# A change to a kernel

A Trainium2 kernel in raw Bass. Each change is traced through the code before it is run; then its result is given, and at the end why.

## The inputs

From the reference program:

~~~python
D_MODEL = 2048
BATCH = 1
SEQ = 256
DEPTH = 2
N_A = DEPTH // 2
N_B = DEPTH - N_A
SSM_WIDTH = D_MODEL
SSM_GROUP = 16
SSM_GROUPS = SSM_WIDTH // SSM_GROUP
SSM_STATE = 64
N_HEADS = 16
N_KV = 4
HPG = N_HEADS // N_KV
HEAD_DIM = D_MODEL // N_HEADS
ATT_WIDTH = N_HEADS * HEAD_DIM
N_BRANCH = 3
CMP_LEN = 32
CMP_STRIDE = 16
SEL_LEN = 64
SEL_TOPK = 16
WINDOW = 512
WIN_QBLOCK = 128
SEL_QCHUNK = 32
SEL_BONUS = 1e3
NEG = -1e30
EPS = 1e-6
DEPTH_2 = 1
GDN_HEADS = 8
GDN_HEAD_DIM = 128
GDN_WIDTH = GDN_HEADS * GDN_HEAD_DIM
GDN_CONV = 4
GDN_CHUNK = 64
MOBA_HEADS = 8
MOBA_HEAD_DIM = 128
MOBA_WIDTH = MOBA_HEADS * MOBA_HEAD_DIM
MOBA_BLOCK = 256
MOBA_TOPK = 3
MOBA_Q_CHUNK = 16
REL_BUCKETS = 32
REL_MAX_DIST = 2048
D_FF = ((8 * D_MODEL // 3 + 255) // 256) * 256
PROJ_SPLITS = (GDN_WIDTH,) * 4 + (GDN_HEADS,) * 2 + (MOBA_WIDTH,) * 3 + (D_MODEL,) * 2
D_PROJ = sum(PROJ_SPLITS)
RMS_EPS = 1e-6
NEG_INF = -1e30
_drawn_inputs = setup_inputs
def setup_inputs(seed=0):
    out = dict(first_inputs(seed))
    for name, value in second_inputs(seed + 1).items():
        if name != "x":
            out[name + "_2"] = value
    return out
def setup_inputs(seed=0):
    import zlib
    import numpy as np
    out = dict(_drawn_inputs(seed))
    spreads = {}
    factors = {'norm_g': 8.0,
     'mod_b': 8.0,
     'ssm_lam_re': 8.0,
     'ssm_b_glu': 8.0,
     'kv_norm_g': 8.0,
     'kv_mod_b': 8.0,
     'cmp_pe': 8.0,
     'cmp_b1': 8.0,
     'cmp_b2': 26.499,
     'q_norm_w_2': 6.084,
     'k_norm_w_2': 5.703}
    for name, (base, spread) in spreads.items():
        noise = np.random.default_rng([zlib.crc32(name.encode()), seed]).standard_normal(out[name].shape)
        drawn = base * np.exp(spread * noise) if base else spread * noise
        out[name] = __import__('jax').numpy.asarray(drawn.astype(out[name].dtype))
    for name, factor in factors.items():
        out[name] = (out[name] * factor).astype(out[name].dtype)
    return out
~~~

## The kernel

This version passes the check below. Parts that the changes do not touch are left out, as marked.

~~~python
import math
from contextlib import ExitStack
import numpy as np
import concourse.bass as bass
import concourse.mybir as mybir
F32 = mybir.dt.float32
ALU = mybir.AluOpType
ACT = mybir.ActivationFunctionType
AX_X = mybir.AxisListType.X
ds = bass.ds
P = 128
T = 256
TT = T // P
D = 2048
KD = D // P
QUARTER = KD // 4
RING = 4
SLOT_COLS = 256
SLOT = KD * SLOT_COLS
G, N, CG = 128, 64, 16
STILES = G * N // P
SBLOCKS = STILES // 4
# ... lines 23 to 32 left out
ROUND = 1.5 * 2.0 ** 23
TWO_PI = 2.0 * math.pi
TURN = float(np.nextafter(np.float32(TWO_PI), np.float32(0)))
TWO_PI_HI = 6.28125
TWO_PI_LO = TWO_PI - TWO_PI_HI
COLS = [("final_g", 16), ("mix_g", 16), ("ffn_g", 16), ("conv_w", 96), ("q_norm", 1), ("k_norm", 1), ("o_norm", 1),
        ("c", 16), ("norm_g", 32), ("mod_b", 128), ("kv_norm_g", 16), ("ssm_d", 16), ("b_glu", 16),
        ("cmp_b1", 2), ("cmp_b2", 2), ("pe", 64), ("lam_re", 64), ("lam_im", 64)]
COL = {}
for _name, _n in COLS:
    COL[_name] = (sum(n for _, n in COLS[:len(COL)]), _n)
NCOLS = sum(n for _, n in COLS)
CONSTS = [("ident", 128), ("causal", 256), ("cum", 128), ("same", 128), ("decay_neg", 128),
          ("strict", 64), ("cmp_neg", 30), ("cmp_one", 30), ("iota", 256)]
CON = {}
# ... lines 48 to 61 stand in the diff
MOD0 = 16
STEPS = 8
LATE = [("zc", 8), ("zs", 16), ("o", 8), ("gdn", 12), ("za", 4), ("qb", 4), ("kb", 4), ("vb", 4),
        ("ga", 8), ("gb", 4), ("gb2", 4), ("bra", 8), ("brb", 8), ("out2", 8)]
LRING = 3
LBASE = {n: sum(c for _, c in LATE[:k]) for k, (n, _) in enumerate(LATE)}
LCOUNT = dict(LATE)
LSLOTS = sum(c for _, c in LATE)
EARLY = sum(n for _, n in ORDER)
SPLIT = {"zc": range(8), "zs": range(16), "o": range(1, 8), "ga": range(1, 8), "gb": range(4), "gb2": range(4),
         "bra": range(1, 8), "brb": (1, 2, 3, 5, 6), "out2": range(1, 8)}
SPLITS = [(n, k) for n, _ in LATE if n in SPLIT for k in SPLIT[n]]
SPLIT_INDEX = {x: m for m, x in enumerate(SPLITS)}
ACTED = ("zc", "zs", "ga", "gb", "gb2")
ACT_BASE = {n: sum(len(SPLIT[m]) for m in ACTED[:k]) for k, n in enumerate(ACTED)}
TURNS = {n: 4 * k for k, n in enumerate(m for m in MIXED if m not in ROWS)}
def build(nc, t):
    ctx = ExitStack()
    with ctx:
        def sb(name, shape):
            return ctx.enter_context(nc.sbuf_tensor(name, shape, F32))
        def sem(name):
            return ctx.enter_context(nc.semaphore(name))
# ... lines 85 to 102 left out
        mod = sb("mod", [P, 128])
# ... lines 104 to 106 left out
        bank = [ctx.enter_context(nc.psum_tensor(f"bank{k}", [P, 512], F32)) for k in range(RING)]
# ... lines 108 to 112 left out
        def col(name, lo=0, n=None):
            o, m = COL[name]
            return cols[:, o + lo:o + lo + (m - lo if n is None else n)]
# ... lines 116 to 125 left out
        SH0, SC0, GT0, KSH, KSC, SH1, SC1, GT1 = (mod[:, 16 * k:16 * k + 16] for k in range(8))
# ... lines 127 to 131 left out
        products = sem("products")
# ... lines 133 to 138 left out
        cols_ready = sem("cols_ready")
# ... lines 140 to 149 left out
        def load(sp, n, r, src):
            dst, from_ = src
            wait_free(sp, n, r)
            sp.dma_start(dst(ring[:, n % RING, :]), from_).then_inc(weights_in[n % RING], 16)
        def stream(sp, name, src):
            steps(sp, name, lambda i, k: load(sp, BASE[name] + k, i, src(i, k)), COUNT[name])
        def mod0_slot(m):
            return (m if m < 4 else 3 * (m // 2) - 1 + m % 2), 8 * (m % 2) + m // 2
        def slice_slot(step):
            return min(4 + 3 * step, BASE["u"] - 1)
        def whole(name, k):
            return (lambda slot: slot[:, 0:SLOT]), t["t_" + name][k]
        def stream_mod0(sp):
            for m in range(2):
                n, tile = mod0_slot(m)
                load(sp, n, 0, whole("mod", tile))
            for step in range(STEPS):
                for m in (2 * step + 2, 2 * step + 3):
                    if m < MOD0:
                        n, tile = mod0_slot(m)
                        load(sp, n, 0, whole("mod", tile))
                load(sp, slice_slot(step), 0, ((lambda slot: slot[:, 0:SLOT // 2]), t["t_uk"][step]))
        U_ROOMS = [arena[:, 4096:8192], xT[:].rearrange("p j n -> p (j n)")]
        u_in = [sem(f"u_in{q}") for q in range(2)]
        u_drained = sem("u_drained")
        def sp_u_rest(sp):
            def dense_load(m):
                if m == 0:
                    sp.wait_ge(k0_ready, 1)
                elif m == 1:
                    sp.wait_ge(h_steps, STEPS)
                else:
                    sp.wait_ge(products, 4 + m - 1)
                sp.dma_start(U_ROOMS[m % 2], t["t_u"][m]).then_inc(u_in[m % 2], 16)
            def pair_load(p):
                for x, (n, r) in enumerate(mod_slots("u", p // 2, p % 2)):
                    load(sp, n, r, whole("mod", 2 * PAIRS["u"] + 2 * p + x))
            pair_load(0)
# ... lines 188 to 196 stand in the diff
                    for x, (n, r) in enumerate(mod_slots(name, i, p)):
                        load(sp, n, r, mod_src(i, 2 * PAIRS[name] + 2 * p + x))
                for p in range(2):
                    for k in (2 * p, 2 * p + 1):
                        n, r = place(name, i, k)
                        load(sp, n, r, src(i, k))
                        if k % 2 == 0:
                            rows(p)
        def tiles_of(name, count=SLOT):
            view = t["t_" + name]
            def src(i, k):
                from_ = view[k:k + 1] if isinstance(i, int) and i == 0 else view[ds(4 * i + k, 1)]
                return (lambda slot: slot[:, 0:count]), from_.rearrange("o p n -> (o p) n")
            return src
        def steps(eng, name, body, count=None):
            count = DENSE[name] if count is None else count
            if count // 4 > 1:
                with eng.Fori(0, count // 4) as i:
                    for k in range(4):
                        body(i, k)
            else:
                for k in range(count - count % 4):
                    body(0, k)
            for k in range(count - count % 4, count):
                body(0, k)
# ... lines 222 to 227 stand in the diff
        def slot_ready(pe, name, i, k):
            n, r = place(name, i, k)
            wait_landed(pe, n, r)
            wait_free(pe, n, r)
            return n % RING
        def dense(pe, name, act, kd=KD, ready=None):
            def body(i, k):
                s = slot_ready(pe, name, i, k)
                w = ring[:, s, :].rearrange("p (j n) -> p j n", n=SLOT_COLS)
                for f in range(2):
                    for j in range(kd):
                        if ready and k == 0 and f == 0 and j % ready[2] == 0:
                            pe.wait_ge(ready[0], ready[1] + j // ready[2] + 1)
                        last = nc.tensor.matmul(bank[s][:, T * f:T * f + T], w[:, j, P * f:P * f + P], act[:, j, :],
                                                start=j == 0, stop=j == kd - 1)
                last.then_inc(products, 1)
            if name not in TURNS:
                steps(pe, name, body)
                return
# ... lines 247 to 252 stand in the diff
        def pe_u_tile(step, o):
            w = ring[:, slice_slot(step) % RING, 0:SLOT // 2].rearrange("p (j n) -> p j n", j=2)
            for j in range(2):
                last = nc.tensor.matmul(bank[o // 2][:, T * (o % 2):T * (o % 2) + T], w[:, j, P * o:P * o + P],
                                        hT[:, 2 * step + j, :], start=step == 0 and j == 0 and o % 2 == 0,
                                        stop=step == STEPS - 1 and j == 1 and o % 2 == 1)
            if step == STEPS - 1 and o % 2:
                last.then_inc(products, 1)
            elif o == 7:
                last.then_inc(slot_free[slice_slot(step) % RING], 1)
        def pe_u_rest(pe):
            for m in range(4):
                pe.wait_ge(u_in[m % 2], 16 * (m // 2 + 1))
                pe.wait_ge(u_drained, m + 1)
                w = U_ROOMS[m % 2].rearrange("p (j n) -> p j n", n=SLOT_COLS)
                for f in range(2):
                    for j in range(KD):
                        last = nc.tensor.matmul(bank[m][:, T * f:T * f + T], w[:, j, P * f:P * f + P], hT[:, j, :],
                                                start=j == 0, stop=j == KD - 1)
                last.then_inc(products, 1)
                if m:
                    mod_columns(pe, "u", (m - 1) // 2, (m - 1) % 2)
        def act_u(act, first):
            for m in range(first, first + 4):
                act.wait_ge(products, m + 1)
                if m == 3:
                    act.nop().then_inc(slot_free[(BASE["u"] - 1) % RING], 1)
                act.wait_ge(params_in, 16 * N_PARAMS)
                nc.scalar.activation(u_all[:, 2 * m:2 * m + 2, :], bank[m % 4][:].rearrange("p (f n) -> p f n", f=2),
                                     ACT.Copy).then_inc(u_drained, 1)
        def dense_slot(pe, name, i, k, act, ready=None):
            s = slot_ready(pe, name, i, k)
            w = ring[:, s, :].rearrange("p (j n) -> p j n", n=SLOT_COLS)
            for f in range(2):
                for j in range(KD):
                    if ready and f == 0 and j % QUARTER == 0:
                        pe.wait_ge(ready[0], ready[1] + j // QUARTER + 1)
                    last = nc.tensor.matmul(bank[s][:, T * f:T * f + T], w[:, j, P * f:P * f + P], act[:, j, :],
                                            start=j == 0, stop=j == KD - 1)
            last.then_inc(products, 1)
        def dense_piece(s, act, first, count):
            w = ring[:, s, :].rearrange("p (j n) -> p j n", n=SLOT_COLS)
            for m in range(first, first + count):
                f, j = m // KD, m % KD
                last = nc.tensor.matmul(bank[s][:, T * f:T * f + T], w[:, j, P * f:P * f + P], act[:, j, :],
# ... lines 298 to 300 left out
        def dense_rows(pe, name, act):
            def body(i, k):
                s = slot_ready(pe, name, i, k)
                w = ring[:, s, :].rearrange("p (j n) -> p j n", n=SLOT_COLS)
                for f in range(TT):
                    for j in range(KD):
                        last = nc.tensor.matmul(bank[s][:, T * f:T * f + T], act[:, j, P * f:P * f + P], w[:, j, :],
# ... lines 308 to 312 left out
        MOD_BANK = {n: 2 + k % 2 for k, n in enumerate(TURNS)}
        MOD_AT = {n: T if n == "u" else 0 for n in TURNS}
        def mod_pair(dve, name, i, k):
            slots, acc = mod_slots(name, i, k), ACC[name]
            dve.wait_ge(acc_used, 2 * i + TURNS[name] + k + 1)
            for n, r in slots:
                wait_landed(dve, n, r)
            s0, s1 = (n % RING for n, _ in slots)
            for j in range(KD):
                at = slice(SLOT_COLS * j, SLOT_COLS * j + SLOT_COLS)
                w, a = ring[:, s0:s1 + 1:s1 - s0, at], acc[:, k % 2]
                if j == 0:
                    nc.vector.tensor_scalar(a, w, c_act[:, j:j + 1], None, ALU.mult)
                else:
                    nc.vector.scalar_tensor_tensor(a, w, c_act[:, j:j + 1], a, ALU.mult, ALU.add)
                if j < KD - 1:
                    dve.drain()
            dve.drain().then_inc(acc_ready, 1)
            for s in (s0, s1):
                nc.vector.nop().then_inc(slot_free[s], 1)
        def mod_columns(pe, name, i, k):
            def column(x, f):
                at = 512 * MOD_BANK[name] + MOD_AT[name] + 4 * k + 2 * x + f
                return aux[:, slice(8 * i + at, 8 * i + at + 1) if isinstance(i, int) else ds(8 * i + at, 1)]
            pe.wait_ge(acc_ready, 2 * i + TURNS[name] + k + 1)
            for x in range(2):
                for f in range(2):
                    last = nc.tensor.matmul(column(x, f), ACC[name][:, k % 2, x, P * f:P * f + P], ones[:, 0:1],
                                            start=True, stop=True)
            last.then_inc(acc_used, 1)
        def dve_mods(dve, name):
            with dve.Fori(0, 2) as i:
                for k in range(2):
                    mod_pair(dve, name, i, k)
            dve_mod_bias(dve, name)
        def dve_mod_bias(dve, name):
            dve.wait_ge(acc_used, TURNS[name] + 6)
            at = 4 * PAIRS[name]
            nc.vector.tensor_tensor(mod[:, at:at + 16], A(MOD_BANK[name], MOD_AT[name], 16), col("mod_b", at, 16), ALU.add)
            dve.drain()
# ... lines 353 to 372 left out
        def drain_to(act, name, dst, func=ACT.Copy, scale=1.0):
            def body(i, k):
                s = product_ready(act, name, i, k)
                at = slice(2 * k, 2 * k + 2) if isinstance(i, int) else ds(8 * i + 2 * k, 2)
                nc.scalar.activation(dst[:, at, :], bank[s][:].rearrange("p (f n) -> p f n", f=2), func,
                                     scale=scale).then_inc(slot_free[s], 1)
            steps(act, name, body)
        def wait_drained(eng, name):
            n = BASE[name] + COUNT[name] - 1
# ... lines 382 to 396 left out
        def pool_squares(pool, name):
# ... lines 398 to 404 left out
            def body(i, k):
                pool.wait_ge(sq_ready, 4 * i + first + k + 1)
                for n, room in enumerate(rooms):
# ... lines 408 to 420 left out
        def act_residual(act, name, dst, k):
            first, sq, sq_gain = SQUARES[name]
            o = COL["final_g"][0]
            def body(i, k):
                s = product_ready(act, name, i, k)
                at = ds(8 * i + 2 * k, 2)
                to, from_ = dst[:, at, :], bank[s][:].rearrange("p (f n) -> p f n", f=2)
                if name == "out":
                    to = to.rearrange("p f (c s) -> p f s c", s=2)
                    from_ = bank[s][:].rearrange("p (f s c) -> p f s c", f=2, s=2)
# ... lines 431 to 564 left out
        def dve_residual(dve, name, out, gate):
            def body(i, k):
                if name in TURNS and k % 2 == 0:
                    mod_pair(dve, name, i, k // 2)
# ... lines 569 to 581 left out
            if name in TURNS:
                dve_mod_bias(dve, name)
# ... lines 584 to 606 left out
        def late_bank(n):
            return bank[2 * (n % 2)], bank[2 * (n % 2) + 1]
        def late_half(name):
            return 4 if name in ("bra", "brb") else 8
        def late_load(sp, name, k, count=SLOT):
# ... lines 612 to 617 left out
        def late_stream(sp, name, first=0, last=None):
# ... lines 619 to 796 left out
                             (cmp_b2r, t["cmp_b2v"].to_broadcast([NCMP, P])),
                             (gdn_rows[:], t["gdn_rows"].to_broadcast([P, 16]))):
                sp.dma_start(dst, src).then_inc(params_in, 16)
        def act_start(act):
            for k in range(RING):
                act.nop().then_inc(slot_free[k], 1)
            act.wait_ge(cols_in, 48)
            nc.scalar.activation(c_act[:], col("c"), ACT.Silu).then_inc(c_ready, 1)
        def dve_start(dve):
            nc.vector.memset(ones[:], 1.0)
            nc.vector.memset(eps[:], EPS)
            dve.wait_ge(x_in, 32)
            nc.vector.reduce_sum(sel[:], ident.rearrange("p (a b) -> p a b", b=32)[:, :, 0], AX_X).then_inc(sel_ready, 1)
            dve.drain().then_inc(x_ready, 1)
        ROW_STAGE = [W[:, SLOT_COLS * k:SLOT_COLS * k + SLOT_COLS] for k in range(2)]
# ... lines 812 to 817 stand in the diff
            pe.wait_ge(sel_ready, 1)
            def columns(m):
                n, tile = mod0_slot(m)
                wait_free(pe, n + RING, 0)
                mod_row_columns(ROW_STAGE[m % 2], A(1, 2 * tile, 2))
            def rows(m):
                n, _ = mod0_slot(m)
                wait_landed(pe, n, 0)
                if m == 0:
                    pe.wait_ge(std_ready, 1)
                else:
                    wait_free(pe, mod0_slot(m - 1)[0] + RING, 0)
                if m // 2 - 1 > FIRST_TURNED or m == 2 * FIRST_TURNED + 3:
                    pe.wait_ge(bT_kept, 2 * (m - 2 * FIRST_TURNED - 2))
                mod_rows(n, MOD_ROWS)
# ... lines 833 to 852 left out
            pe.wait_ge(bT_kept, SBLOCKS)
# ... lines 854 to 862 left out
        def dve_norm0(dve, step):
# ... lines 864 to 866 left out
            nc.vector.tensor_tensor(SH0[:, at], A(1, first, 2), col("mod_b", first, 2), ALU.add)
            nc.vector.tensor_tensor(SC0[:, at], A(1, 16 + first, 2), col("mod_b", 16 + first, 2), ALU.add)
            dve.drain()
            nc.vector.scalar_tensor_tensor(gain[:, at], SC0[:, at], 1.0, col("norm_g", first, 2), ALU.add, ALU.mult)
# ... lines 871 to 880 left out
        u_all, z_all = tiles(B(0)), tiles(B(1))
# ... lines 882 to 926 left out
        def dve_ssm_params(dve):
            lr, li = col("lam_re"), col("lam_im")
# ... lines 929 to 1008 left out
        def pe_transposed(pe, b):
# ... lines 1010 to 1021 left out
            if b == SBLOCKS - 1:
# ... lines 1023 to 1034 left out
        def both(x):
            return x.rearrange("p (k o n) -> p k o n", k=4, o=1).to_broadcast([P, 4, 2, P])
        def act_trig(act, b):
            act.wait_ge(frac_ready, b + 1)
            if b > 1:
                act.wait_ge(turned, b - 1)
                act.wait_ge(z_sined, b - 1)
            nc.scalar.activation(NSIN[b % 2], PH, ACT.Sin, scale=-TURN)
            nc.scalar.activation(COS[b % 2], PH, ACT.Sin, scale=TURN / 2)
            act.drain()
            nc.scalar.activation(COS[b % 2], COS[b % 2], ACT.Square)
            act.drain()
            nc.scalar.activation(COS[b % 2], COS[b % 2], ACT.Copy, scale=-2.0, bias=1.0).then_inc(trig_ready, 1)
        def z_place(b):
            m = b // 2
# ... lines 1050 to 1056 stand in the diff
            def finish(b):
                act.wait_ge(ysum_ready, b + 1)
                nc.scalar.activation(u_all[:, b, :], u_all[:, b, :], ACT.Gelu_apprx_tanh).then_inc(y_kept, 1)
            for b in range(SBLOCKS):
                if b + 1 < SBLOCKS:
                    act_trig(act, b + 1)
                if b:
                    finish(b - 1)
                if b % 2:
                    i, k, n, m, row, turn = z_place(b)
                    s = product_ready(act, "z", i, k)
                    nc.scalar.copy(z_all[:, 2 * m:2 * m + 2, :],
                                   bank[s][:].rearrange("p (f n) -> p f n", f=2)).then_inc(slot_free[s], 1)
                    act.wait_ge(rows_ready_m, MOD0 + m + 1)
                    act.wait_ge(cols_ready, MOD0 + m)
                    nc.scalar.copy(rstd[:], z_rows[:, 0:SLOT_COLS]).then_inc(slot_free[row % RING], 1)
            finish(SBLOCKS - 1)
            act.drain()
            nc.scalar.activation(B(1), B(1), ACT.Silu).then_inc(z_kept, 1)
        def pe_ssm(pe):
            def inputs(b):
                pe.wait_ge(bu_used, b + 1)
                for r in range(2):
                    for s in range(2):
                        for k in range(4):
                            rows = slice(32 * k, 32 * k + 32)
                            at = P * (2 * s + r)
                            last = nc.tensor.matmul(A(k, P * r, P), BT[rows, b, at:at + P], u_all[rows, b, P * s:P * s + P],
                                                    start=s == 0, stop=s == 1)
                last.then_inc(bu_ready, 1)
            def outputs(b):
                pe.wait_ge(turned, b + 1)
# ... lines 1089 to 1095 stand in the diff
                    nc.tensor.matmul(y[rows, 0:P], K0[rows, 32 * b:32 * b + 32], u_all[rows, b, 0:P], start=True, stop=False)
                for m, (c, z, r) in enumerate(((CA_RE, zc, 0), (CA_RE, zs, 1), (CA_IM, zs, 0), (CA_IM, zc, 1))):
                    for k in range(4):
                        rows, at = slice(32 * k, 32 * k + 32), 32 * (4 * b + k)
                        nc.tensor.matmul(y[rows, 1:P], c[:, at:at + 32], z[:, k, r, 0:P - 1], start=False, stop=m == 3)
                for m, (c, z, r) in enumerate(((C_RE, zc, 0), (C_RE, zs, 1), (C_IM, zs, 0), (C_IM, zc, 1))):
                    for k in range(4):
                        rows, at = slice(32 * k, 32 * k + 32), 32 * (4 * b + k)
                        last = nc.tensor.matmul(y[rows, P:2 * P], c[:, at:at + 32], z[:, k, r, :], start=m == 0, stop=m == 3)
                last.then_inc(y_ready, 1)
            pe.wait_ge(u_drained, 8)
            inputs(0)
# ... lines 1108 to 1114 stand in the diff
                    slot_ready(pe, "z", i, k)
                dense_piece(n % RING, hT, KD * (b % 2), KD)
                if b % 2 == 0:
                    if m:
                        old, old_turn = row_place(m - 1)
                        wait_free(pe, old + RING, old_turn)
                        mod_row_columns(rstd[:], z_rows[:, 256 + 2 * m - 2:256 + 2 * m])
# ... lines 1122 to 1130 stand in the diff
        def dve_turns(dve, b):
            dve.wait_ge(turns_ready, b + 1)
            nc.vector.tensor_scalar(ROUNDED, PH, ROUND, ROUND, ALU.add, ALU.subtract).then_inc(rounded, 1)
        def dve_ssm(dve):
# ... lines 1135 to 1141 stand in the diff
                z, ms, zc = planes(Z[b % 2]), planes(MS), planes(ZC)
                w = aux[:].rearrange("p (k x n) -> p k x n", k=4, x=4)[:, :, 0:2, :]
                co, si = COS[b % 2], NSIN[b % 2]
                dve.wait_ge(trig_ready, b + 1)
                dve.wait_ge(bu_ready, b + 1)
                dve.wait_ge(frac_ready, min(b + 2, SBLOCKS))
                v.tensor_tensor(ms, w, both(si), ALU.mult)
                if b > 1:
                    dve.wait_ge(z_sined, b - 1)
                v.tensor_tensor(z, w, both(co), ALU.mult).then_inc(bu_used, 1)
                dve.drain()
                v.tensor_tensor(z[:, :, 0, :], z[:, :, 0, :], ms[:, :, 1, :], ALU.subtract)
                v.tensor_tensor(z[:, :, 1, :], z[:, :, 1, :], ms[:, :, 0, :], ALU.add)
                dve.drain()
                for k in range(4):
                    m = mag2[:, 4 * b + k:4 * b + k + 1].to_broadcast([P, P])
                    for r in range(2):
                        v.tensor_tensor_scan(z[:, k, r, :], m, z[:, k, r, :], 0.0, ALU.mult, ALU.add)
                if b + 2 < SBLOCKS:
                    dve_turns(dve, b + 2)
                dve.drain()
                if b:
                    finish(b - 1)
                co3 = co.rearrange("p (k n) -> p k n", k=4)
                v.tensor_tensor(zc[:, :, 0, :], z[:, :, 0, :], co3, ALU.mult)
                v.scalar_tensor_tensor(zc[:, :, 1, :], z[:, :, 1, :], -1.0, co3, ALU.mult, ALU.mult)
                dve.drain().then_inc(turned, 1)
            finish(SBLOCKS - 1)
# ... lines 1170 to 1176 stand in the diff
            def turns_of(b):
                if b:
                    pool.wait_ge(trig_ready, b)
                f = turns[:, 4 * b:4 * b + 4].rearrange("p (a o) -> p a o", o=1).to_broadcast([P, 4, P])
                even = cst("iota").rearrange("p (o c s) -> p o s c", o=1, s=2)[:, :, 0, :].to_broadcast([P, 4, P])
                g.tensor_tensor(PH.rearrange("p (k n) -> p k n", k=4), f, even, ALU.mult)
                pool.drain().then_inc(turns_ready, 1)
                pool.wait_ge(rounded, b + 1)
                g.tensor_tensor(PH, PH, ROUNDED, ALU.subtract).then_inc(frac_ready, 1)
            pool.wait_ge(angle_ready, 1)
            pool.wait_ge(x_in, 32)
            pool.wait_ge(h_ready, 4)
            for b in range(2):
                turns_of(b)
            for b in range(SBLOCKS):
                if b + 2 < SBLOCKS:
                    turns_of(b + 2)
                pool.wait_ge(turned, b + 1)
                if b:
                    pool.wait_ge(y_ready, b)
                g.tensor_tensor(planes(ZS), planes(Z[b % 2]), both(NSIN[b % 2]), ALU.mult)
                pool.drain().then_inc(z_sined, 1)
        def act_glu(act):
            s_all = tiles(B(2))
            def body(i, k):
                s = product_ready(act, "glu", i, k)
                for f in range(2):
                    at = 2 * k + f
                    o = COL["b_glu"][0] + at
                    last = nc.scalar.activation(s_all[:, ds(8 * i + at, 1), :].rearrange("p a n -> p (a n)"),
                                                bank[s][:, T * f:T * f + T], ACT.Sigmoid,
                                                bias=cols[:, ds(8 * i + o, 1)])
# ... lines 1209 to 1219 stand in the diff
                nc.vector.tensor_tensor(B(2, 512 * s, 512), B(2, 512 * s, 512), B(1, 512 * s, 512),
                                        ALU.mult).then_inc(glu_ready, 1)
            dve_mod_bias(dve, "glu")
        def pool_glu(pool):
            pool.wait_ge(y_kept, SBLOCKS)
            pool.wait_ge(z_kept, 1)
            nc.gpsimd.tensor_tensor(B(1), B(1), B(0), ALU.mult).then_inc(yz_ready, 1)
        KC, VC, KS, KW = (B(4, 1024 * k, 1024) for k in range(4))
        v_row = E[:].rearrange("p (b t n) -> p b t n", b=2, t=TT)
        cmp_in = [[B(5, 2048 * k + 1024 * h, 1024) for h in range(2)] for k in range(2)]
        q_all = tiles(B(0))
        zn = arena[:, 4096:4 * 4096].rearrange("p (j n) -> p j n", n=T)
        hid = W[:, 0:120].rearrange("p (k n) -> p k n", k=2)
        kcT = W[:, 128:188]
# ... lines 1234 to 1262 left out
        def dve_norm1(dve):
            dve_rstd(dve, 1)
            dve_modulated(dve, tiles(B(0)), col("kv_norm_g"), KSC, KSH)
            dve_mods(dve, "kv")
            dve_modulated(dve, hT[:], col("norm_g", 16, 16), SC1, SH1)
        def act_kv(act):
            drain_to(act, "kv", tiles(B(4)))
            def body(i, k):
                s = product_ready(act, "kvrow", i, k)
                nc.scalar.copy(v_row[:, k // 2, :, SLOT_COLS * (k % 2):SLOT_COLS * (k % 2) + SLOT_COLS],
                               bank[s][:].rearrange("p (t n) -> p t n", t=TT)).then_inc(slot_free[s], 1)
            steps(act, "kvrow", body)
        def dve_cmp_in(dve):
            wait_drained(dve, "kv")
            for k, src in ((0, KC), (1, VC)):
                for h in range(2):
                    pe_ = col("pe", 32 * k + 16 * h, 16)
# ... lines 1280 to 1282 left out
        def pe_cmp(pe):
            pe.wait_ge(cmp_ready, 1)
            for k in range(2):
                s = slot_ready(pe, "cmp", 0, k)
                for l in range(CMP_LEN):
                    x = cmp_in[k][l // 16].rearrange("p (h a l) -> p h a l", h=KV, l=16)
                    x = x[:, :, l // 16:l // 16 + NCMP, l % 16]
                    last = nc.tensor.matmul(bank[s][:, 0:60].rearrange("p (h a) -> p h a", h=KV),
# ... lines 1291 to 1298 left out
        def act_cmp(act):
            for k in range(2):
                s = product_ready(act, "cmp", 0, k)
                nc.scalar.activation(hid[:, k, :], bank[s][:, 0:60], ACT.Gelu_apprx_tanh,
                                     bias=col("cmp_b1", k, 1)).then_inc(hid_act, 1)
# ... lines 1304 to 1306 left out
            nc.scalar.activation(kcT, A(1, 0, 60), ACT.Identity, bias=col("cmp_b2", 0, 1)).then_inc(kc_kept, 1)
# ... lines 1308 to 1363 left out
        def reached(g, k, steps_):
            done = FILL0
            for u, pair in enumerate(FILLS[g]):
                for place_, count in enumerate(pair):
# ... lines 1368 to 1375 left out
        def act_attend(act):
# ... lines 1377 to 1386 left out
            for g in range(KV):
# ... lines 1388 to 1392 left out
                for u, (b, f) in enumerate(UNITS):
# ... lines 1394 to 1432 left out
        def pe_attend(pe):
            pe.wait_ge(kc_kept, 1)
            late_split(pe, "zs", 0, h_quarters, zc_halves, (ZC_H, ZC_H3))
            for g in range(KV):
# ... lines 1437 to 1457 left out
                for u, (b, f) in enumerate(UNITS):
# ... lines 1459 to 1488 left out
        def dve_attend(dve):
# ... lines 1490 to 1498 left out
            for g in range(KV):
# ... lines 1500 to 1533 left out
                for u, (b, f) in enumerate(UNITS):
# ... lines 1535 to 1618 left out
        def dve_final0(dve):
# ... lines 1620 to 1636 left out
            dve_modulated(dve, xT[:], col("final_g"), None, None, signal=False)
# ... lines 1638 to 1688 left out
        def dve_conv(dve, it):
# ... lines 1690 to 1693 left out
            cw = col("conv_w").rearrange("p (j k) -> p j k", k=4)
# ... lines 1695 to 1897 left out
        def act_scan(act):
            def body(h):
# ... lines 1900 to 1908 left out
                for m, x in enumerate((ebeta, edec, beta)):
# ... lines 1910 to 2054 left out
        def dve_norms(dve):
            v = nc.vector
            v.tensor_scalar(q_scaled, col("q_norm"), SCALE, None, ALU.mult)
# ... lines 2058 to 2065 left out
            for s in range(2):
# ... lines 2067 to 2074 left out
                v.scalar_tensor_tensor(r, r, (q_scaled, col("k_norm"))[s], aux[:], ALU.mult, ALU.mult).then_inc(norm_used, 1)
# ... lines 2076 to 2079 left out
            v.scalar_tensor_tensor(x, x, col("o_norm"), aux[:], ALU.mult, ALU.mult).then_inc(norm_used, 1)
# ... lines 2081 to 2146 left out
        def act_moba(act):
            for u, (g, f) in enumerate(MB):
# ... lines 2149 to 2157 left out
        def pe_moba(pe):
# ... lines 2159 to 2161 left out
            for u, (g, f) in enumerate(MB):
# ... lines 2163 to 2185 left out
        def dve_moba(dve):
            v = nc.vector
            for u, (g, f) in enumerate(MB):
# ... lines 2189 to 2255 left out
        HALF = KD // 2
# ... lines 2257 to 2288 left out
        def sp_ffn(sp):
            def load(n, from_, half=HALF):
                sp.dma_start(ffn_slot[n % FRING][:, 0:4 * half * P], from_).then_inc(f_in[n % FRING], 16)
            gu, down = t["t_gu"], t["t_down"]
            for n in range(FRING):
                sp.wait_ge(late_done, LSLOTS - LRING + n + 1)
                load(n, gu[n])
            with sp.Fori(0, LOOPS_GU - 1) as i:
                for r in range(6):
                    sp.wait_ge(f_done, 6 * i + r + 1)
                    load(FRING + r, gu[ds(6 * i + FRING + r, 1)].rearrange("o p n -> (o p) n"))
            for n in range(FRING + 6 * (LOOPS_GU - 1), GU):
                sp.wait_ge(f_done, n - FRING + 1)
                load(n, gu[n])
            with sp.Fori(0, LOOPS_DOWN) as i:
                for r in range(6):
# ... lines 2305 to 2307 left out
                    load(GU + r, down[ds(2 * i + r // 3, 1), :, at].rearrange("o p n -> (o p) n"), half)
        def pe_products(n, pair, half, x, halves, begins=True, ends=True):
            w, (s1, s2, s3, s4), (x1, x2, x3, x4) = weights(n, half), sums(n, half), halves
            first, second = bank[2 * pair], bank[2 * pair + 1]
            for out, group in ((first, ((w[:, 0, 0], x[0][0]), (w[:, 1, 0], x[1][0]), (s2, x2))),
                               (second, ((s1, x1), (s3, x3), (s4, x[1][1]), (w[:, 1, 1], x4)))):
                for q, (a, b) in enumerate(group):
# ... lines 2315 to 2320 left out
        def pe_ffn(pe):
            for n in range(PLAIN):
# ... lines 2323 to 2325 left out
                last = pe_behind("out2", w, bank[2 * n]) if n else pe_ahead(pe, "out2", w, bank[2 * n])
# ... lines 2327 to 2346 left out
        def act_keep(act, pair, firsts, done):
            loop_wait(act, f_first, firsts)
            nc.scalar.copy(f_keep[pair][:, 0:P], bank[2 * pair][:, 0:P]).then_inc(f_kept, 1)
            loop_wait(act, f_done, done)
            nc.scalar.copy(f_keep[pair][:, P:2 * P], bank[2 * pair + 1][:, 0:P]).then_inc(f_kept, 1)
# ... lines 2352 to 2385 left out
        def dve_joined(dve, pair, dst, kept):
            v = nc.vector
            c1, c5 = f_keep[pair][:, 0:P], f_keep[pair][:, P:2 * P]
            first, second = bank[2 * pair], bank[2 * pair + 1]
# ... lines 2390 to 2413 left out
        def dve_ffn(dve):
# ... lines 2415 to 2419 left out
            nc.vector.tensor_tensor(hid_tiles[:, 0:2, :], bank[0][:].rearrange("p (f n) -> p f n", f=2), rep(rstd[:], 2), ALU.mult)
# ... lines 2421 to 2423 left out
            nc.vector.tensor_tensor(f_up.rearrange("p (f n) -> p f n", f=2), bank[2][:].rearrange("p (f n) -> p f n", f=2),
# ... lines 2425 to 2438 left out
                if r % 3 == 2:
                    dve_joined(dve, m, f_gate, 4 * i + 2 * (GU - PLAIN + m + 1))
                    at = slice(4 * i + 2 * m, 4 * i + 2 * m + 2) if isinstance(i, int) else ds(4 * i + 2 * m, 2)
                    nc.vector.tensor_tensor(xT[:, at, :], xT[:, at, :], f_gate.rearrange("p (f n) -> p f n", f=2), ALU.add)
                    dve.drain().then_inc(x_ready, 1)
            with dve.Fori(0, LOOPS_DOWN - 1) as i:
                for r in range(6):
                    down(i, r)
            for r in range(6):
                down(LOOPS_DOWN - 1, r, r < 5)
        block = ctx.enter_context(nc.Block())
        @block.sync
        def _(sp):
            sp_start(sp)
            mod_tiles = tiles_of("mod")
# ... lines 2454 to 2461 stand in the diff
            for name in ("out", "kv"):
                stream_mixed(sp, name, tiles_of(name), mod_tiles)
            stream(sp, "kvrow", tiles_of("kvrow"))
            stream(sp, "cmp", tiles_of("cmp"))
            stream_mixed(sp, "q", tiles_of("q"), mod_tiles)
            for name in ("zc", "zs", "o", "gdn", "za"):
                late_stream(sp, name)
            sp_solve(sp)
            for name in ("qb", "kb"):
                late_stream(sp, name)
            sp_rel(sp)
            late_stream(sp, "vb")
            late_stream(sp, "ga", 0, 2)
            sp_solved(sp)
            sp_rel_out(sp)
            late_stream(sp, "ga", 2)
            late_stream(sp, "gb", 0, 3)
            sp_bias(sp)
            late_stream(sp, "gb", 3)
            for name in ("gb2", "bra", "brb", "out2"):
                late_stream(sp, name)
            sp_ffn(sp)
            for q in range(4):
                at = slice(QUARTER * q, QUARTER * q + QUARTER)
                sp.wait_ge(x_ready, 1 + 3 * 8 + QUARTER // 2 * (q + 1))
                sp.dma_start(t["out"][:, at, :], xT[:, at, :]).then_inc(stored, 16)
            sp.wait_ge(stored, 16 * 4)
        @block.tensor
        def _(pe):
            pe_mean_square(pe, B(2))
            pe_mod0(pe)
# ... lines 2493 to 2498 stand in the diff
            dense_rows(pe, "kvrow", tiles(B(0)))
            pe_cmp(pe)
            dense(pe, "q", hT, ready=(h_ready, 8, QUARTER))
            pe_gates(pe)
            for s in range(LCOUNT["zc"]):
                late_split(pe, "zc", s, h_quarters, zc_halves, (ZC_H, ZC_H3))
                if s == 0:
                    pe_gates_fold(pe)
            pe_attend(pe)
            pe_late_residual(pe, "o", tiles(B(1)), o_halves, O_H)
            for s in range(LCOUNT["gdn"]):
                if s < AHEAD:
                    pe_gdn_ahead(pe, s)
                else:
                    late_plain(pe, "gdn", s, hT)
# ... lines 2514 to 2625 left out
            pool_ssm(pool)
            pool_glu(pool)
            pool_squares(pool, "out")
            pool_attend(pool)
            pool_squares(pool, "o")
            pool_squares(pool, "out2")
        @block.vector
        def _(dve):
            dve_start(dve)
            dve_ssm_params(dve)
            dve.wait_ge(c_ready, 1)
            dve_ssm_matrices(dve)
            for step in range(3, STEPS):
                dve_norm0(dve, step)
            nc.vector.nop().then_inc(h_ready, 4)
# ... lines 2641 to 2647 stand in the diff
            dve_residual(dve, "out", tiles(B(3)), GT0)
            dve_norm1(dve)
            dve_cmp_in(dve)
            dve_cmp(dve)
            dve_mods(dve, "q")
            dve_zc(dve)
            dve_attend(dve)
            nc.vector.tensor_tensor(gain[:], col("final_g"), col("mix_g"), ALU.mult)
            dve_late_residual(dve, "o", tiles(B(1)), o_halves, tiles(B(2)), GT1, gain)
            dve_final0(dve)
            dve_fold_beta(dve)
            dve_conv(dve, 0)
            dve_beta(dve)
            dve_conv(dve, 1)
            dve_beta_sums(dve)
# ... lines 2663 to 2678 left out
            dve_late_residual(dve, "out2", tiles(B(0)), o_halves, tiles(B(2)), None, col("ffn_g"))
# ... lines 2680 to 2708 left out
def ring_tiles(x, w_qg, w_in, kv):
# ... lines 2710 to 2715 left out
    return {
        "mod": cut(np.concatenate([x["mod_w"][0], x["kv_mod_w"], x["mod_w"][1]], 1)),
        "uk": x["ssm_w_in"][0][:, 0:D // 2].reshape(STEPS, 2, P, D // 2).transpose(0, 2, 1, 3).reshape(STEPS, P, -1),
        "u": cut(x["ssm_w_in"][0][:, D // 2:D]), "z": cut(x["ssm_w_in"][0][:, D:2 * D]),
        "glu": cut(x["ssm_w_glu"][0]), "out": cut(x["ssm_w_out"][0]),
        "kv": cut(kv[:, 0:D]), "kvrow": part(kv, D, "kvrow"),
# ... lines 2722 to 2731 left out
def lay_out(x):
# ... lines 2733 to 2737 left out
    packed = {
        "c": feat(x["c"]), "norm_g": feat(x["norm_g"]),
        "mod_b": feat(np.concatenate([x["mod_b"][0], x["kv_mod_b"], x["mod_b"][1]])),
        "kv_norm_g": feat(x["kv_norm_g"]), "ssm_d": feat(x["ssm_d"]), "b_glu": feat(x["ssm_b_glu"]),
# ... lines 2742 to 2750 left out
    kv = x["w_kv"].reshape(D, 6, 512)[:, [0, 1, 2, 4, 3, 5]].reshape(D, 3072)
# ... lines 2752 to 2770 left out
    out |= {"t_" + n: w for n, w in ring_tiles(x, w_qg, w_in, kv).items()}
# ... lines 2772 to 2778 left out
def kernel(**inputs):
# ... lines 2780 to 2782 left out
    arrays = lay_out(inputs)
# ... lines 2784 to 2787 left out
~~~

## The check

Each version is built for the chip and then run in the instruction-level simulator with its race detector on. The run must end, and the outputs must be finite and agree with the reference within bounds. A version can fail by a data race, a semaphore race, a deadlock, NaN or inf, wrong values, a read of memory that it has not written, or a refusal by the build. The simulator fills memory that was never written with NaN and refuses most reads of bytes that still belong to an earlier tile.

## Change 1, to the kernel above

~~~diff
--- before.py
+++ after.py
@@ -48,14 +48,14 @@
 for _name, _n in CONSTS:
     CON[_name] = (sum(n for _, n in CONSTS[:len(CON)]), _n)
 NCON = sum(n for _, n in CONSTS)
-ORDER = [("mod0", 24), ("u", 8), ("z", 16), ("glu", 16), ("out", 16), ("kv", 16), ("kvrow", 4),
+ORDER = [("mod0", 24), ("u", 6), ("z", 16), ("gt", 2), ("glu", 16), ("out", 16), ("kv", 16), ("kvrow", 4),
          ("cmp", 2), ("q", 16)]
 BASE = {}
 for _name, _n in ORDER:
     BASE[_name] = sum(n for _, n in ORDER[:len(BASE)])
 COUNT = dict(ORDER)
 MIXED = ("u", "z", "glu", "out", "kv", "q")
-DENSE = {n: 0 if n == "mod0" else 8 if n == "u" else c // 2 if n in MIXED else c for n, c in ORDER}
+DENSE = {n: 0 if n in ("mod0", "gt") else 8 if n == "u" else c // 2 if n in MIXED else c for n, c in ORDER}
 PBASE = {n: sum(DENSE[m] for m, _ in ORDER[:k]) for k, (n, _) in enumerate(ORDER)}
 PAIRS = {"mod0": 0} | {n: 8 + 4 * k for k, n in enumerate(MIXED)}
 ROWS = ("mod0", "z")
@@ -188,9 +188,12 @@
             dense_load(0)
             dense_load(1)
             pair_load(1)
-            for p in (2, 3):
-                dense_load(p)
-                pair_load(p)
+            dense_load(2)
+            pair_load(2)
+            dense_load(3)
+        def sp_u_last(sp):
+            for x, (n, r) in enumerate(mod_slots("u", 1, 1)):
+                load(sp, n, r, whole("mod", 2 * PAIRS["u"] + 6 + x))
         def stream_mixed(sp, name, src, mod_src):
             with sp.Fori(0, COUNT[name] // 8) as i:
                 def rows(p):
@@ -222,6 +225,8 @@
         def place(name, i, k):
             return (BASE[name] + 4 * (k // 2) + 3 * (k % 2), 2 * i) if name in MIXED else (BASE[name] + k, i)
         def mod_slots(name, i, k):
+            if name == "u" and (i, k) == (1, 1):
+                return [(BASE["gt"] + x, 0) for x in range(2)]
             if name == "u":
                 return [(BASE[name] + 2 * k + x, i) for x in range(2)]
             return [(BASE[name] + 4 * k + (2 - x if name == "q" else 1 + x), 2 * i) for x in range(2)]
@@ -247,6 +252,8 @@
             pairs = DENSE[name] // 2
             for m in range(DENSE[name]):
                 body(m // 4, m % 4)
+                if (name, m) == ("glu", 0):
+                    mod_columns(pe, "u", 1, 1)
                 if m % 2 == 0 and m:
                     mod_columns(pe, name, (m // 2 - 1) // 2, (m // 2 - 1) % 2)
             mod_columns(pe, name, (pairs - 1) // 2, (pairs - 1) % 2)
@@ -812,6 +819,7 @@
         FIRST_TURNED = 3
         MOD_ROWS = A(0, 0, T)
         h_steps = sem("h_steps")
+        z_bias_done = sem("z_bias_done")
         def pe_mod0(pe):
             pe.nop().then_inc(acc_used, 2)
             pe.wait_ge(c_ready, 1)
@@ -1050,7 +1058,7 @@
             i, k = m // 4, m % 4
             n, r = place("z", i, k)
             return i, k, n, m, *row_place(m)
-        z_rows = bank[1][:]
+        z_rows = bank[0][:]
         def row_place(m):
             return BASE["z"] + 4 * (m % 4 // 2) + 1 + m % 2, 2 * (m // 4)
         def act_ssm(act):
@@ -1089,7 +1097,7 @@
                 pe.wait_ge(z_sined, b + 1)
                 if b:
                     pe.wait_ge(ysum_ready, b)
-                y = bank[2][:, 0:T]
+                y = bank[3][:, 0:T]
                 zc, zs = planes(ZC), planes(ZS)
                 for k in range(4):
                     rows = slice(32 * k, 32 * k + 32)
@@ -1108,7 +1116,7 @@
             for b in range(SBLOCKS):
                 if b:
                     outputs(b - 1)
-                if b and b + 1 < SBLOCKS:
+                if b + 1 < SBLOCKS:
                     inputs(b + 1)
                 i, k, n, m, row, turn = z_place(b)
                 if b % 2 == 0:
@@ -1122,9 +1130,6 @@
                     wait_landed(pe, row, turn)
                     wait_free(pe, row, turn)
                     mod_rows(row, z_rows[:, 0:SLOT_COLS])
-                if b == 0:
-                    mod_columns(pe, "u", 1, 1)
-                    inputs(1)
             outputs(SBLOCKS - 1)
             wait_free(pe, row + RING, turn)
             mod_row_columns(rstd[:], z_rows[:, 256 + 14:256 + 16])
@@ -1135,7 +1140,7 @@
             v = nc.vector
             def finish(b):
                 dve.wait_ge(y_ready, b + 1)
-                v.scalar_tensor_tensor(u_all[:, b, :], u_all[:, b, :], col("ssm_d", b, 1), bank[2][:, 0:T],
+                v.scalar_tensor_tensor(u_all[:, b, :], u_all[:, b, :], col("ssm_d", b, 1), bank[3][:, 0:T],
                                        ALU.mult, ALU.add).then_inc(ysum_ready, 1)
             dve_turns(dve, 1)
             for b in range(SBLOCKS):
@@ -1170,7 +1175,8 @@
         def dve_z_bias(dve):
             dve.wait_ge(cols_ready, MOD0 + 8)
             at = 4 * PAIRS["z"]
-            nc.vector.tensor_tensor(mod[:, at:at + 16], z_rows[:, 256:272], col("mod_b", at, 16), ALU.add)
+            nc.vector.tensor_tensor(mod[:, at:at + 16], z_rows[:, 256:272], col("mod_b", at, 16),
+                                    ALU.add).then_inc(z_bias_done, 1)
             dve.drain()
         def pool_ssm(pool):
             g = nc.gpsimd
@@ -1209,11 +1215,14 @@
                 last.then_inc(slot_free[s], 1)
             steps(act, "glu", body)
         def dve_glu(dve):
+            dve_z_bias(dve)
+            mod_pair(dve, "u", 1, 1)
             for s in range(DENSE["glu"]):
                 if s % 2 == 0:
                     mod_pair(dve, "glu", s // 4, s // 2 % 2)
+                if s == 2:
+                    dve_mod_bias(dve, "u")
                 if s == 0:
-                    dve_z_bias(dve)
                     dve.wait_ge(yz_ready, 1)
                 n, r = place("glu", s // 4, s % 4)
                 dve.wait_ge(slot_free[n % RING], r + n // RING + 2)
@@ -2454,8 +2463,9 @@
             stream_mod0(sp)
             sp_params(sp)
             sp_u_rest(sp)
-            for name in ("z", "glu"):
-                stream_mixed(sp, name, tiles_of(name), mod_tiles)
+            stream_mixed(sp, "z", tiles_of("z"), mod_tiles)
+            sp_u_last(sp)
+            stream_mixed(sp, "glu", tiles_of("glu"), mod_tiles)
             sp.wait_ge(y_kept, SBLOCKS)
             sp.dma_start(w_gate[:].rearrange("p j n -> p (j n)"), t["w_gate"]).then_inc(x_again, 16)
             sp.dma_start(xT[:], t["xT"]).then_inc(x_again, 16)
@@ -2493,6 +2503,7 @@
             pe_u_rest(pe)
             pe_ssm(pe)
             pe.wait_ge(y_kept, SBLOCKS)
+            pe.wait_ge(z_bias_done, 1)
             dense(pe, "glu", u_all)
             pe_residual(pe, "out", tiles(B(2)), (glu_ready, 0, 2))
             dense(pe, "kv", tiles(B(0)), ready=(h_ready, 4, QUARTER))
@@ -2641,7 +2652,8 @@
             dve_k0(dve)
             nc.vector.nop().then_inc(bu_used, 1)
             dve_turns(dve, 0)
-            dve_mods(dve, "u")
+            for p in range(3):
+                mod_pair(dve, "u", p // 2, p % 2)
             dve_ssm(dve)
             dve_glu(dve)
             dve.wait_ge(x_again, 32)
~~~

### Trace

1. Hunks in order.
- ORDER: "u" 8→6, new "gt" 2; DENSE gives "gt" 0.
- sp_u_rest drops pair 3, and sp_u_last loads it.
- mod_slots("u",1,1) maps to gt.
- dense adds mod_columns(u,1,1) after glu m=0.
- New semaphore z_bias_done.
- z_rows moves from bank 1 to bank 0, and y (in outputs and finish) from bank 2 to bank 3.
- inputs(1) moves to the head of b=0; the old b==0 block goes.
- dve_z_bias increments z_bias_done.
- dve_glu gains z bias first, mod_pair(u,1,1), and the u bias at s=2.
- The sync stream is z, gt, glu; PE waits z_bias_done before glu.
- DVE runs three u pairs in place of dve_mods("u").

2. Ring numbers. BASE is u 24, z 30, gt 46, glu 48, as 24+6+16+2=48. glu and everything later, EARLY included, keep their numbers. PBASE: u 8, z 8, gt 0, so product counts stay. The u pairs are 24,25; 26,27; and 24,25 with r=1, which stand for 28,29. Slot 0 carries 24,28,32,36,40,44,48; slot 1 carries 25,29,33,37,41,45,49; slot 2 carries 26,30,34,38,42,46,50; slot 3 carries 27,31,35,39,43,47,51. No turn is skipped or doubled. wait_free's body is left out, but dve_glu's `r + n // RING + 2` for "freed" fits one count per turn plus act_start's 1.

3. Does the strided pair view stay legal? `ring[:, s0:s1 + 1:s1 - s0, at]` needs s0 < s1. gt gives 46%4=2 and 47%4=3, and 28,29 give 0,1. z rows at 31,32 are slots 3,0, which would break the view, but z is in ROWS and goes through mod_rows, one tile at a time. Tile indices: 2*8+6+x, the same tiles 22 and 23 as before.

4. Banks in the SSM. z dense places are 30,33,34,37, so banks 2,1,2,1. z_rows takes bank 0 and y bank 3, disjoint from both and from each other. The first uses follow `pe.wait_ge(u_drained, 8)`, when ACT has drained all four banks. No other printed access touches banks 0 or 3 inside pe_ssm. Groups in y keep their order, so the written bits behave as before.

5. glu dense places are 48,51,52,55: banks 0 and 3. Could the first glu matmul hit bank 0 while DVE reads z_rows[256:272]? The read carries the z_bias_done increment and PE has `pe.wait_ge(z_bias_done, 1)` before dense glu. ACT's last copy of z_rows precedes the `wait_free(pe, row + RING, turn)` at the end of pe_ssm (row 36, turn 2, slot 0). Bank 3 was last read by finish(31), which `y_kept` covers through ysum_ready.

6. Does z_bias_done deadlock? DVE reaches dve_z_bias after finish(31). It waits cols_ready 24, raised by PE's last mod_row_columns, before PE waits. mod_pair no longer stands in front of it. The order is acyclic.

7. inputs(1) at the head of b=0 waits bu_used 2. One comes from the nop, the other from DVE b=0, which needs trig_ready 1, bu_ready 1 and frac_ready 2. inputs(0) has been issued. frac_ready 2 comes from Pool turns_of(1), which needs trig_ready 1 and rounded 2; dve_turns(1) opens dve_ssm. None needs the z piece or its loads. At b=1, outputs(0) then inputs(2) is the old order. At b=31 inputs is skipped.

8. Accumulator counts. acc_used starts at 2; u columns (0,0),(0,1),(1,0) bring 5 in pe_u_rest. DVE mod_pair(u,1,1) waits 4 and raises acc_ready to 4. mod_pair(glu,0,0) waits 5, already met, and writes half 0 while (1,1) lies in half 1. PE after glu m=0 waits acc_ready 4 and makes acc_used 6. DVE at s=2 waits 6 for glu(0,1), then the bias waits 0+6. glu columns wait 5 to 8, and their bias waits 10. All meet.

9. Loop at the handover. The sync queue loads 46 after 42 is freed, 47 after 43, then 48 after 44 and 49 after 45; 50 waits for DVE to free 46. DVE needs only 46,47 for that. PE's glu body 0 needs 48. DVE's s=0 waits slot_free[0] ≥ 14, from ACT after that product. PE's mod_columns(u,1,1) needs only acc_ready 4, given before. No cycle closes here. In the early phase, dropping pair 3 only lets the queue go on to 30, whose slot 2 is freed by mod_pair(u,0,1).

10. Do u columns survive until s=2? They lie at aux bank 2, columns 256 to 271. inputs writes A(k,0..255); glu columns use aux bank 3. A start clears bits, not data, by the Trainium skill's PSUM page, and these columns are finished sums. "out" columns go to aux bank 2 only after DVE produces out pairs, later. PE cannot leave dense glu before DVE's last glu pair, past s=2, so no collision with the bias read. GT0 is columns 32 to 47 of mod, first read in dve_residual out.

11. Removed wait: DVE formerly met acc_used 6 before dve_ssm. Could DVE b=0 overwrite ACC["u"] half 0 under the (1,0) columns? DVE b=0 waits bu_ready 1 on inputs(0), issued after those columns, and the Trainium skill's TensorE page says matmuls complete in program order. ACT's act_trig(1) may now start earlier; whether COS or NSIN share ACC["u"] is in left-out lines.

12. The late write of ACC["u"] by mod_pair(u,1,1) meets, on other queues, Silu in B(1), Pool on B(1) and B(0), and sigmoid into B(2). ACC's placement is left out, so no clash can be shown. If it shares SSM scratch, y_ready of the last block already follows z_sined and turned, so that scratch is dead.

13. Drains: dve_z_bias keeps its drain, mod_pair drains between dependent steps, dve_mod_bias drains. Operands keep shape and type; bank 0 is a legal VectorE input, with cols in SBUF as the other.

14. Weighing: every printed count, slot and bank closes. The riskiest new access is the glu product into bank 0 over z_rows, closed by `pe.wait_ge(z_bias_done, 1)`. The remaining doubt is the unseen place of ACC["u"]. The forecast is a pass.

Verdict before the run: it passes the check (chance of passing: 79 in 100).

### Result

The version passed the check.

## Why change 1 passed

A near version failed with a data race:

~~~text
PsumBankConflict: PSUM bank conflict (core 0): DVE READ(bank0) and the earlier PE WRITE(bank0) both use PSUM bank 0, partitions 0-31, and nothing orders them: the earlier instruction is PE instruction #2028 and engine DVE is only synchronized with PE instructions through #1996.
Prior Instruction I-3176 :  PE Matmult out=[dt.float32@bank0_set+256:[[512, 128], [1, 256]]] in=[dt.float32@arena_set+3840:[[24576, 128], [1, 256]], dt.float32@ring_set+3968:[[16384, 128], [1, 128]]] start_tensor_calc=False stop_tensor_calc=True tile_size=(128, 128) tile_position=(0, 0)  update:S[products]++1
[cut]
~~~

From that version to this one:

~~~diff
--- before.py
+++ after.py
@@ -820,4 +820,5 @@
         MOD_ROWS = A(0, 0, T)
         h_steps = sem("h_steps")
+        z_bias_done = sem("z_bias_done")
         def pe_mod0(pe):
             pe.nop().then_inc(acc_used, 2)
@@ -1175,5 +1176,6 @@
             dve.wait_ge(cols_ready, MOD0 + 8)
             at = 4 * PAIRS["z"]
-            nc.vector.tensor_tensor(mod[:, at:at + 16], z_rows[:, 256:272], col("mod_b", at, 16), ALU.add)
+            nc.vector.tensor_tensor(mod[:, at:at + 16], z_rows[:, 256:272], col("mod_b", at, 16),
+                                    ALU.add).then_inc(z_bias_done, 1)
             dve.drain()
         def pool_ssm(pool):
@@ -1214,4 +1216,5 @@
             steps(act, "glu", body)
         def dve_glu(dve):
+            dve_z_bias(dve)
             mod_pair(dve, "u", 1, 1)
             for s in range(DENSE["glu"]):
@@ -1221,5 +1224,4 @@
                     dve_mod_bias(dve, "u")
                 if s == 0:
-                    dve_z_bias(dve)
                     dve.wait_ge(yz_ready, 1)
                 n, r = place("glu", s // 4, s % 4)
@@ -2502,4 +2504,5 @@
             pe_ssm(pe)
             pe.wait_ge(y_kept, SBLOCKS)
+            pe.wait_ge(z_bias_done, 1)
             dense(pe, "glu", u_all)
             pe_residual(pe, "out", tiles(B(2)), (glu_ready, 0, 2))
~~~

The tightest place is PSUM bank 0 at the handover to glu. `z_rows = bank[0][:]` holds the z columns that `dve_z_bias` reads at 256:272, and the first glu product, ring place 48, writes `bank[s]` with s = 48 % 4 = 0 over all 512 columns. `.then_inc(z_bias_done, 1)` on that read and `pe.wait_ge(z_bias_done, 1)` before `dense(pe, "glu", u_all)` put the read first.

In the near version both were missing. `y_kept` orders PE behind the last y sum, not behind the bias read. The message shows a PE matmul into bank 0 at +256, with ring slot 0 and the last tile of `u_all` (arena 3840 = 15 × 256) and `products` incremented: the end of glu product 0. The DVE reader is cut from the message; it is likely the `z_rows[:, 256:272]` read.

The older kernel had `z_rows` in bank 1, while glu products used banks 0 and 3, so no wait was needed. The deciding rule is in the message and in the Trainium skill's PSUM page: two engines may not touch one bank and quadrant unordered. Here the product would also overwrite the columns themselves.

On a chip. No chip run of this version is shown, and a pass in the simulator leaves that open.

The trace in hindsight. The forecast was right. Step 5 decided it: glu places 48, 51, 52, 55 give banks 0 and 3, and the z bias read is ordered by `z_bias_done`, which is the line that the near version lacks. Two slips in numbers do not change the verdict. Steps 5, 6 and 7 call the last SSM block 31 (`finish(31)`, "At b=31"), but SBLOCKS = 128 * 64 // 128 // 4 = 16, so it is block 15. Step 2 gives "u 8, z 8, gt 0" as PBASE; these are the DENSE counts, and PBASE is u 0, z 8, gt 16 and glu 16, so the product counts do stay. The other numbers agree in the recount: z products in banks 2 and 1, last row 36 at turn 2 in slot 0, `acc_used` 5 before glu and 6 after the late columns, slot 0 count 14. Steps 2, 11 and 12 leaned on left-out lines: the body of `wait_free`, where COS and NSIN lie, and the place of `ACC["u"]`. The pass settles those doubts for the simulator only.

To carry over. When a PSUM scratch region moves to another bank, list which later products land in that bank by ring place modulo the ring size, and check that the first such matmul is ordered behind the last read by another engine, directly as with `z_bias_done` or through another engine as with `y_kept`.
